# A change to a kernel

A Trainium2 kernel in Tile for eight cores. Each change is traced through the code before it is run; then its result is given, and at the end why.

## The inputs

From the reference program:

~~~python
D_MODEL = 1024
BATCH = 1
SEQ = 256
DEPTH = 2
CTX_LEN = 256
GRID_W = 64
POOL_GROUPS = 4
POOL_WINDOWS = (2, 4, 8, 16)
POOL_GROUP_DIM = 64
POOL_WIDTH = POOL_GROUPS * POOL_GROUP_DIM
NA_HEADS = 4
NA_HEAD_DIM = 64
NA_WIDTH = NA_HEADS * NA_HEAD_DIM
NA_WIN_ROWS = 8
NA_WIN_COLS = 16
NA_QCOLS = 16
NA_KCOLS = NA_QCOLS + NA_WIN_COLS
SGU_GROUPS = 4
SGU_GROUP_DIM = 64
SGU_WIDTH = SGU_GROUPS * SGU_GROUP_DIM
SGU_CHUNK = 128
MLA_HEADS = 4
MLA_Q_RANK = 256
MLA_KV_RANK = 128
MLA_NOPE_DIM = 64
MLA_ROPE_DIM = 32
MLA_V_DIM = 64
MLA_WIDTH = MLA_HEADS * MLA_V_DIM
MLA_SCALE = (MLA_NOPE_DIM + MLA_ROPE_DIM) ** -0.5
ROPE_BASE = 10000.0
ATTN_Q_BLOCK = 128
MIX_WIDTH = POOL_WIDTH + NA_WIDTH + SGU_WIDTH + MLA_WIDTH
IN_A = POOL_WIDTH
IN_B = 3 * NA_WIDTH
IN_C = 2 * SGU_WIDTH
IN_D = MLA_Q_RANK + MLA_KV_RANK + MLA_ROPE_DIM
OFF_B = IN_A
OFF_C = OFF_B + IN_B
OFF_D = OFF_C + IN_C
IN_WIDTH = OFF_D + IN_D
N_EXPERTS = 16
N_EXPERT_GROUPS = 4
TOP_K = 2
D_EXPERT = 256
~~~

The reference program's inputs, by name, type and shape, before any split over the cores:

~~~text
x: bfloat16 [1, 256, 1024]
c: bfloat16 [1, 1024]
ctx: bfloat16 [1, 256, 1024]
c_ctx: bfloat16 [1024]
ada_w: bfloat16 [2, 1024, 6144]
ada_b: bfloat16 [2, 6144]
norm1_g: bfloat16 [2, 1024]
norm2_g: bfloat16 [2, 1024]
w_in: bfloat16 [2, 1024, 1952]
w_out: bfloat16 [2, 1024, 1024]
pool_w: bfloat16 [2, 4, 64, 64]
pool_s: bfloat16 [2, 256]
na_rpb: bfloat16 [2, 4, 15, 31]
sgu_norm_g: bfloat16 [2, 256]
sgu_w: bfloat16 [2, 4, 128, 128]
sgu_b: bfloat16 [2, 4, 128]
mla_q_norm_g: bfloat16 [2, 256]
mla_w_uq: bfloat16 [2, 256, 384]
mla_kv_norm_g: bfloat16 [2, 128]
mla_w_ukv: bfloat16 [2, 128, 512]
router_w: bfloat16 [1024, 16]
router_b: bfloat16 [16]
moe_w_gate: bfloat16 [2, 16, 1024, 256]
moe_w_up: bfloat16 [2, 16, 1024, 256]
moe_w_down: bfloat16 [2, 16, 256, 1024]
final_g: bfloat16 [1024]
~~~

## The kernel

This version passes the check below. Parts that the changes do not touch are left out, as marked.

~~~python
import numpy as np
import ml_dtypes
import concourse.bass as bass
from concourse import mybir
BF = mybir.dt.bfloat16
HF = mybir.dt.float16
F32 = mybir.dt.float32
ACTF = mybir.ActivationFunctionType
ALU = mybir.AluOpType
AX = mybir.AxisListType
G8 = [list(range(8))]
EPS = 1e-6
# ... lines 13 to 66 left out
def kernel(tc, ins, outs):
# ... lines 68 to 74 left out
    cst_d = nc.inline_tensor(cst_np, name="cst_tab")
# ... lines 76 to 79 left out
    V, S, P, T, Y = nc.vector, nc.scalar, nc.gpsimd, nc.tensor, nc.sync
    def act(out, in_, func, **kw):
        return nc.scalar.activation(out=out, in_=in_, func=func, **kw)
    import contextlib
    with contextlib.ExitStack() as es:
        sb = es.enter_context(tc.sbuf_pool(name="sb", bufs=1))
        wk = es.enter_context(tc.sbuf_pool(name="wk", bufs=2))
        pb = es.enter_context(tc.psum_pool(name="pb", bufs=4))
        pz = es.enter_context(tc.psum_pool(name="pz", bufs=4))
        def t_(shape, dt, name, tag=None):
            return sb.tile(shape, dt, name=name, tag=tag) if tag else sb.tile(shape, dt, name=name)
# ... lines 91 to 95 left out
        def big(name):
            return pb.tile([128, 512], F32, name=name, tag="big")
        def small(name):
            return pz.tile([128, 512], F32, name=name, tag="small")
        def after(inst, prev):
# ... lines 101 to 138 stand in the diff
            wt = t_([128, 8, 192], BF, f"wt_{l}")
            W3.append(w3), WT.append(wt)
            for n, (dst, base) in enumerate(((w3[:, :, 0:64], 256), (w3[:, :, 64:128], 1024), (wt[:, :, 128:192], 1280), (wt[:, :, 0:64], 768), (wt[:, :, 64:128], 0))):
                if n == 1 and mid is not None:
                    mid()
                q = Y.dma_start(out=dst, in_=hd(l, base))
# ... lines 145 to 155 stand in the diff
        V.memset(eps[:], EPS)
        lnm = t_([128, 1], F32, "lnm")
        V.memset(lnm[:], -0.5 * float(np.log(96.0)))
        c40 = t_([128, 1], F32, "c40")
        V.memset(c40[:], 40.0)
        psc = pz.tile([128, 2], BF, name="psc", tag="small")
        T.transpose(psc[:], crow[:], idb[0:2, 0:2])
        cT = t_([128, 2], F32, "cT")
        V.tensor_copy(out=cT[:], in_=psc[:])
        ce = t_([128, 2], F32, "ce")
        V.tensor_scalar(out=ce[:], in0=cT[:], scalar1=-80.0, scalar2=None, op0=ALU.max)
        act(ce[:], ce[:], ACTF.Exp, scale=-1.0)
        V.tensor_scalar(out=ce[:], in0=ce[:], scalar1=1.0, scalar2=None, op0=ALU.add)
# ... lines 169 to 179 stand in the diff
        class Modulation:
            def __init__(self, l, c0, c1):
                self.l, self.c0, self.c1, self.n = l, c0, c1, c1 - c0
            def partial(self):
                l, c0, n = self.l, self.c0, self.n
                ps = small("psm")
                for o in range(n):
                    T.matmul(ps[:, 2 * o : 2 * o + 2], ada[l][:, 128 * (c0 + o) : 128 * (c0 + o) + 128], sc[:], start=True, stop=True)
                mine = w_([128, 96], F32, "mine")
                V.tensor_copy(out=mine[:, 0 : 2 * n], in_=ps[:, 0 : 2 * n])
                self.every = every = t_([128, 8, 96], F32, f"ev{l}{c0}", tag="ev")[:, :, 0 : 2 * n]
                with tc.collective(replica_groups=G8, shared_outs=[every], sems=1) as cc:
                    (recv,) = cc.sems
                    inc = cc.remote_dma_broadcast_einops(every, mine[:, 0 : 2 * n], remote_sem=recv, repeat="R p f -> S p R f")
                    cc.wait_inc(recv, inc, acquire=[every])
                    sent.append(cc.last_trigger)
# ... lines 196 to 212 left out
        def bc(ap, n=32):
            return ap.unsqueeze(2).to_broadcast([128, ap.shape[1], n])
        def inv_rms_a(x):
            sq = w_([128, 8, 32], BF, "sq")
            ms = small("ms")
            for hf in range(2):
                act(sq[:, 4 * hf : 4 * hf + 4], x[:, 4 * hf : 4 * hf + 4], ACTF.Square)
# ... lines 220 to 222 left out
        def inv_rms_b(ms):
            lr = w_([128, 32], F32, "lr")
            act(lr[:], ms[:, 0:32], ACTF.Ln, scale=1.0 / 1024, bias=eps[:])
            act(lr[:], lr[:], ACTF.Exp, scale=-0.5)
            return lr[:].unsqueeze(1).to_broadcast([128, 8, 32])
        class Norm:
            def __init__(self, x, a, b):
                self.x, self.a, self.b = x, a, b
            def stats(self):
                self.ms = inv_rms_a(self.x)
                self.t1 = w_([128, 8, 32], F32, "t1")
                V.tensor_tensor(out=self.t1[:], in0=self.x[:], in1=bc(self.a), op=ALU.mult)
                self.lrb = inv_rms_b(self.ms)
# ... lines 236 to 244 stand in the diff
                (recv,) = cc.sems
                inc = cc.remote_dma_broadcast_einops(every[:], hb[:], remote_sem=recv, repeat="R p k t -> S p k R t")
                cc.wait_inc(recv, inc, acquire=[every[:]])
                sent.append(cc.last_trigger)
            return every
        def a2a(out, in_, stream):
            with tc.collective(replica_groups=G8, shared_outs=[out], sems=1, stream=stream) as cc:
                (recv,) = cc.sems
                inc = cc.remote_dma_broadcast_einops(out, in_, remote_sem=recv, rearrange="R p S f -> S p R f")
                cc.wait_inc(recv, inc, acquire=[out])
                sent.append(cc.last_trigger)
        STR = ("lat", "ctx")
        xT = [t_([128, 8, 32], F32, f"xT{v}") for v in range(2)]
        XN, psx = [], []
        def plain(v):
            psx.append(pz.tile([128, 8, 32], BF, name=f"psx{v}", tag="small"))
# ... lines 261 to 280 stand in the diff
        Y.dma_start(out=ukv[:], in_=ins["mla_w_ukv"].rearrange("l p c -> p l c"))
        rope = t_([128, 384], F32, "rope")
        Y.dma_start(out=rope[64:128], in_=rkq_d[bass.ds(s, 1)].rearrange("a p f -> (a p) f"))
        ropek, ropeq = rope[:, 0:256], rope[:, 256:384]
        BA = []
        def load_bias(l):
            ba = t_([128, 2, 4, 64], BF, f"biasa{l}")
            rp = ins["na_rpb"]
            for qr in range(4):
                base = l * 465 + (7 - qr) * 31 + 15 - 63
                src = bass.AP(rp.tensor if hasattr(rp, "tensor") else rp, base, [[1, 64], [31, 4], [1, 64]])
                Y.dma_start(out=ba[64 * (qr % 2) : 64 * (qr % 2) + 64, qr // 2], in_=src)
# ... lines 293 to 300 stand in the diff
                paced(Y.dma_start(out=ada[l][:, c : c + 1024], in_=ins["ada_w"][l, :, c : c + 1024]))
        wo, wg, wu, wd = [], [], [], []
        def load_wo(l):
            o = t_([128, 4, 2, 1024], BF, f"wo{l}")
            src = ins["w_out"][l]
            for hh in range(2):
                for pair, off, base in ((0, 0, 256), (0, 64, 0), (1, 0, 768), (1, 64, 512)):
                    paced(Y.dma_start(out=o[off : off + 64, 2 * hh : 2 * hh + 2, pair, :], in_=src[base + 128 * hh : base + 128 * hh + 128].rearrange("(h p) n -> p h n", p=64)))
            wo.append(o)
        def moe_tiles(l):
            wg.append(t_([128, 2, 8, 256], BF, f"wg{l}", tag="wg"))
            wu.append(t_([128, 2, 8, 256], BF, f"wu{l}", tag="wu"))
            wd.append(t_([128, 2, 2, 1024], BF, f"wd{l}", tag="wd"))
        def load_up(l, e, gate=None):
            for t, nm in ((wg[l], "moe_w_gate"), (wu[l], "moe_w_up")):
                for kk in range(0, 8, 4):
                    q = Y.dma_start(out=t[:, e, kk : kk + 4], in_=ins[nm][l, e].rearrange("(k p) f -> p k f", p=128)[:, kk : kk + 4])
                    if gate is not None:
                        after(q, gate)
                        gate = None
                    paced(q)
# ... lines 322 to 330 left out
        Y.dma_start(out=ws0[:], in_=ins["sgu_w"].rearrange("l g p q -> p (l g) q"))
        smb = t_([4, 64], BF, "smb")
        Y.dma_start(out=smb[0:2], in_=ins["pool_s"][:, :])
        Y.dma_start(out=smb[2:4], in_=ins["sgu_norm_g"][:, :])
        band = t_([128, 2, 128], HF, "band")
        Y.dma_start(out=band[:], in_=band_d[bass.ds(pid, 1)].rearrange("a (k p) f -> p (a k) f", p=128))
        poolw = t_([64, 2, 64], BF, "poolw")
        Y.dma_start(out=poolw[:], in_=ins["pool_w"].rearrange("l g c d -> c (l g) d"))
        sgub = t_([128, 2, 128], BF, "sgub")
        Y.dma_start(out=sgub[64:128], in_=ins["sgu_b"].rearrange("l g q -> g l q").to_broadcast([64, 2, 128]))
# ... lines 341 to 344 left out
        Y.dma_start(out=rw0[:], in_=ins["router_w"].rearrange("(k p) e -> p k e", p=128))
        Y.dma_start(out=rb0[:], in_=ins["router_b"][:].unsqueeze(0).to_broadcast([64, 16]))
        moe_tiles(0)
        load_up(0, 0)
        mod_a.finish()
        pfill = small("fill")
        for _ in range(6):
# ... lines 352 to 360 stand in the diff
        rb = t_([64, 16], F32, "rb")
        def small_tables():
            pss_ = pz.tile([128, 4], BF, name="pssm", tag="small")
            T.transpose(pss_[64:128], smb[:], idb[0:4, 0:4])
            V.tensor_copy(out=sm[64:128], in_=pss_[64:128])
            pst = pz.tile([128, 256], BF, name="pst", tag="small")
            for l in range(2):
                T.transpose(pst[:, 128 * l : 128 * l + 128], ws0[:, l], idb)
            V.tensor_copy(out=wsT[:].rearrange("p l q -> p (l q)"), in_=pst[:])
        def make_bias(l):
            bo = t_([128, 256], BF, f"biaso{l}")
            pfl = pb.tile([128, 2, 4, 64], F32, name=f"pfl{l}", tag="big")
# ... lines 373 to 379 left out
        KEY = {}
        def keyset(l):
            KEY[l] = dict(
                kna=w_([64, 512], HF, "kna"), kml=w_([96, 512], HF, "kml"),
                vml=w_([128, 4, 64], HF, "vml"), tok=w_([128, 4, 128], HF, "tok"))
        QRY = {}
        class InProj:
# ... lines 387 to 390 left out
            def nat(self, k):
                return self.hl[:, k].rearrange("p r t -> p (r t)")
            def halve(self):
                self.hown = hown = w_([128, 8, 128], HF, "hown")
                V.tensor_copy(out=hown[:].rearrange("p k (r t) -> p k r t", t=16), in_=self.hl[:, :, :, bass.ds(s * 16, 16)])
            def ckv(self):
                l, v = self.l, self.v
                self.pa = pa = big("pa")
                for k in range(8):
                    T.matmul(pa[:, 0:256], W4[l][:, k, 256:384], self.nat(k), start=(k == 0), stop=(k == 7))
                self.sqk = w_([128, 256], BF, "sqk")
                act(self.sqk[:], pa[:, 0:256], ACTF.Square)
                self.ckg = w_([128, 256], HF, "ckg")
                if v == 0:
                    act(self.ckg[:], pa[:, 0:256], ACTF.Copy, scale=gqk[:, 4 + l : 5 + l])
                else:
                    V.tensor_scalar(out=self.ckg[:], in0=pa[:, 0:256], scalar1=gqk[:, 4 + l : 5 + l], scalar2=None, op0=ALU.mult)
            def cq(self):
                l = self.l
                hown = self.hown
                self.pc = pc = big("pc")
                for j in range(2):
                    for k in range(8):
                        T.matmul(pc[:, 128 * j : 128 * j + 128], W4[l][:, k, 128 * j : 128 * j + 128], hown[:, k, :], start=(k == 0), stop=(k == 7))
                self.sqq = w_([128, 256], BF, "sqq")
                act(self.sqq[:], pc[:, 0:256], ACTF.Square)
                self.cqg = w_([128, 2, 128], HF, "cqg")
# ... lines 418 to 434 stand in the diff
                T.matmul(pn[:, 0:256], ones[:], sqk[:], start=True, stop=True)
                for j in range(2):
                    T.matmul(pn[:, 256 + j : 257 + j], sqk[:, 128 * j : 128 * j + 128], ones[:, 0:1], start=True, stop=True)
                rk = w_([128, 258], F32, "rk")
                act(rk[:], pn[:, 0:258], ACTF.Ln, scale=1.0 / 128, bias=eps[:])
                act(rk[:], rk[:], ACTF.Exp, scale=-0.5)
                pu = small("pu")
                T.matmul(pu[0:64, 0:256], ukv[:, l, 0:64], ckg[:], start=True, stop=True)
                for j in range(2):
                    T.matmul(pu[:, 256 + 64 * j : 320 + 64 * j], ckg[:, 128 * j : 128 * j + 128], ukv[:, l, 64:128], start=True, stop=True)
# ... lines 445 to 451 stand in the diff
                act(self.qna[:], pc[0:64, 256:384], ACTF.Copy, scale=0.125)
            def q_ml(self):
                l, v, sqq, cqg = self.l, self.v, self.sqq, self.cqg
                pq = small("pq")
                for j in range(2):
                    T.matmul(pq[:, 0:128], ones[:], sqq[:, 128 * j : 128 * j + 128], start=(j == 0), stop=(j == 1))
                for j in range(2):
                    T.matmul(pq[:, 128:256], uq[:, 2 * l + j, :], cqg[:, j], start=(j == 0), stop=(j == 1))
                rq = w_([128, 128], F32, "rq")
                act(rq[:], pq[:, 0:128], ACTF.Ln, scale=1.0 / 256, bias=eps[:])
                act(rq[:], rq[:], ACTF.Exp, scale=-0.5, bias=lnm[:])
                self.qml = qml = w_([96, 128], HF, "qml")
                if v == 0:
                    V.tensor_tensor(out=qml[0:64], in0=pq[0:64, 128:256], in1=rq[0:64], op=ALU.mult)
                    rtq = w_([128, 128], F32, "rtq")
                    V.tensor_tensor(out=rtq[64:128], in0=rq[64:128], in1=ropeq[64:128], op=ALU.mult)
# ... lines 468 to 473 left out
            def sgu(self):
                l, pc, hown = self.l, self.pc, self.hown
                for k in range(8):
                    T.matmul(pc[:, 384:448], hown[:, k, :], WT[l][:, k, 128:192], start=(k == 0), stop=(k == 7))
                xs = t_([128, 192], F32, f"gx{l}{self.v}", tag=f"gx")
                V.tensor_scalar(out=xs[:], in0=pc[:, 256:448], scalar1=-7.5, scalar2=None, op0=ALU.max)
                self.xs = xs
            def gelu(self, step):
# ... lines 482 to 502 left out
            def tok(self, pool):
                l, v, K = self.l, self.v, self.K
                pk = small("pk")
                n = 128 if pool else 64
                for j in range(2):
                    for k in range(8):
                        T.matmul(pk[:, 128 * j : 128 * j + n], self.nat(k)[:, 128 * j : 128 * j + 128], WT[l][:, k, 0:n], start=(k == 0), stop=(k == 7))
                act(K["tok"][:, 2 * v : 2 * v + 2, 0:n], pk[:, 0:256].rearrange("p (j c) -> p j c", j=2)[:, :, 0:n], ACTF.Copy)
        def st(ap):
            return ap.rearrange("p (r t) -> p r t", t=16)
        class Attend:
# ... lines 514 to 516 left out
            def scores(self, ps):
# ... lines 518 to 525 left out
                nm, rs = w4_([128, 1], F32, "nm"), w4_([128, 1], F32, "rs")
# ... lines 527 to 530 left out
            def diag(self):
                rs = self.rs
                V.reciprocal(out=rs[:], in_=rs[:])
                self.dg = w4_([128, 128], HF, "dg")
                V.tensor_scalar(out=self.dg[:], in0=idb, scalar1=rs[:], scalar2=None, op0=ALU.mult)
            def turn(self):
                n = self.n
                pt = big("psT")
                for j in range(n // 128):
                    T.matmul(pt[:, 128 * j : 128 * j + 128], self.pr[:, 128 * j : 128 * j + 128], self.dg[:], start=True, stop=True)
                self.pts = pts = w_([128, 512], HF, "pts")
                half = n // 2
                act(pts[:, 0:half], pt[:, 0:half], ACTF.Copy)
                V.tensor_copy(out=pts[:, half:n], in_=pt[:, half:n])
            def values(self, dst):
                po = small("po")
                nt = self.n // 128
                for j in range(nt):
                    T.matmul(po[0:64, 0:128], self.vt[:, (self.c0 // 128) + j, 0:64], self.pts[:, 128 * j : 128 * j + 128], start=(j == 0), stop=(j == nt - 1))
                V.tensor_copy(out=dst, in_=st(po[0:64, 0:128]))
        BIAS = {}
        class Mix:
            def __init__(self, l, v, I):
                self.l, self.v, self.I = l, v, I
                K = KEY[l]
# ... lines 556 to 558 left out
            def dst(self, pair, off):
                return self.ml[off : off + 64, :, pair, :]
            def pool(self):
                l, v, K = self.l, self.v, KEY[self.l]
                self.pd = pd = small("pd")
                for hf in range(2):
                    T.matmul(pd[0:64, 0:128], K["tok"][:, 2 * v + hf, 64:128], band[:, hf, :], start=(hf == 0), stop=(hf == 1))
                self.dT = w_([64, 128], HF, "dT")
                act(self.dT[:], pd[0:64, 0:128], ACTF.Copy)
            def pool2(self):
                l, pd = self.l, self.pd
                T.matmul(pd[64:128, 128:256], poolw[:, l], self.dT[:], start=True, stop=True)
                V.tensor_scalar(out=self.dst(0, 64), in0=st(pd[64:128, 128:256]), scalar1=sm[64:128, l : l + 1], scalar2=None, op0=ALU.mult)
            def gating(self):
                l = self.l
                pm = small("pm")
                T.matmul(pm[64:128, 0:128], self.I.vg[:], wsT[:, l], start=True, stop=True)
                mx = w_([128, 128], F32, "mx")
                V.scalar_tensor_tensor(out=mx[64:128], in0=pm[64:128, 0:128], scalar=sm[64:128, 2 + l : 3 + l], in1=sgub[64:128, l], op0=ALU.mult, op1=ALU.add)
                V.tensor_tensor(out=self.dst(1, 64), in0=st(mx[64:128]), in1=st(self.I.ge[64:128, 0:128]), op=ALU.mult)
# ... lines 579 to 582 left out
        def gated_add(x, ps, gate):
            tg = w_([128, 4, 32], F32, "tg")
            V.tensor_tensor(out=tg[:], in0=ps.rearrange("p (m t) -> p m t", t=32), in1=bc(gate), op=ALU.mult)
            V.tensor_tensor(out=x, in0=x, in1=tg[:], op=ALU.add)
# ... lines 587 to 593 stand in the diff
                for hf in range(2):
                    pw = small(f"pwo{hf}")
                    for m in range(4 * hf, 4 * hf + 4):
                        i = 0
                        for hh in range(4):
                            for pair in range(2):
                                T.matmul(pw[:, 32 * (m % 4) : 32 * (m % 4) + 32], wo[l][:, hh, pair, 128 * m : 128 * m + 128], mrv[:, hh, pair], start=(i == 0), stop=(i == 7))
# ... lines 601 to 613 stand in the diff
                for k in range(8):
                    T.matmul(pl[0:32, 0:16], self.h2f[:, k, :], rw[:, k, :], start=(k == 0), stop=(k == 7))
                V.tensor_scalar(out=dst, in0=pl[0:32, 0:16], scalar1=-87.0, scalar2=None, op0=ALU.max)
        def route(scr, n):
            def g_(shape, name):
                return w_([64] + shape, F32, name)[0:n]
            act(scr, scr, ACTF.Exp, scale=-1.0)
            V.tensor_scalar(out=scr, in0=scr, scalar1=1.0, scalar2=None, op0=ALU.add)
            V.reciprocal(out=scr, in_=scr)
            bs = g_([4, 2, 2], "bs")
            V.tensor_tensor(out=bs.rearrange("p g a b -> p (g a b)"), in0=scr, in1=rb[0:n], op=ALU.add)
# ... lines 625 to 627 left out
            t1, t2, t3 = g_([4], "tt1"), g_([4], "tt2"), g_([4], "tt3")
# ... lines 629 to 644 left out
            dgt = t_([64, 16, 32], HF, f"dgt{n}", tag="dgt")
            for v in range(n // 32):
                r = slice(32 * v, 32 * v + 32)
                V.tensor_tensor(out=dgt[r], in0=self_[r].unsqueeze(2).to_broadcast([32, 16, 32]),
                                in1=idb[r, r].unsqueeze(1).to_broadcast([32, 16, 32]), op=ALU.mult)
            return dgt
        def route_send(dgt, nv):
            gsnd = t_([128, 8, 2, 64], HF, f"gsnd{nv}", tag="gsnd")
            for v in range(nv):
                r = slice(32 * v, 32 * v + 32)
                pg = small("pgb")
                T.matmul(pg[:], ones[r, :], dgt[r].rearrange("p e t -> p (e t)"), start=True, stop=True)
                act(gsnd[:, :, v], pg[:].rearrange("p (r f) -> p r f", r=8), ACTF.Copy)
            grc = t_([128, 8, 2, 64], HF, f"grc{nv}", tag="grc")
            f = 64 * nv
            if nv == 2:
                a2a(grc[:].rearrange("p r v f -> p r (v f)"), gsnd[:].rearrange("p r v f -> p r (v f)"), None)
            else:
                a2a(grc[:, :, 0], gsnd[:, :, 0], None)
            return [grc[:, :, v] for v in range(nv)]
# ... lines 665 to 673 stand in the diff
            def gate(self):
                self.G = self.mm(wg[self.l], "pg")
            def silu(self):
                se = w_([128, 512], F32, "sil")
                act(se[:], self.G[:], ACTF.Relu, bias=c40[:])
                act(se[:], se[:], ACTF.Exp, scale=-1.0, bias=c40[:])
# ... lines 680 to 687 stand in the diff
            def weigh(self, grc):
                e = self.e
                V.tensor_tensor(out=self.hid[:, 2 * e : 2 * e + 2, :].rearrange("p f (r t) -> p f r t", t=32), in0=self.sg[:].rearrange("p (f r t) -> p f r t", f=2, t=32),
                                in1=grc[:, :, 32 * e : 32 * e + 32].unsqueeze(1).to_broadcast([128, 2, 8, 32]), op=ALU.mult)
        def moe_down(l, v, hid):
            ys = [t_([128, 8, 4, 32], BF, f"ys{i}_{l}{v}", tag=f"ys{i}") for i in range(2)]
            yr = [t_([128, 8, 128], BF, f"yr{i}_{l}{v}", tag=f"yr{i}") for i in range(2)]
            with tc.collective(replica_groups=G8, shared_outs=[yr[0][:], yr[1][:]], sems=2, stream=STR[v]) as cc:
                for half in range(2):
                    for mp in range(2):
                        py2 = big("py2")
                        for mi in range(2):
                            m = 4 * half + 2 * mp + mi
                            for j in range(4):
                                T.matmul(py2[:, 256 * mi : 256 * mi + 256], wd[l][:, j // 2, j % 2, 128 * m : 128 * m + 128], hid[:, j, :], start=(j == 0), stop=(j == 3))
                        dsty = ys[half][:, :, 2 * mp : 2 * mp + 2, :].rearrange("p r m t -> p m r t")
                        srcy = py2[:].rearrange("p (m r t) -> p m r t", m=2, t=32)
                        if mp == 0:
                            act(dsty, srcy, ACTF.Copy)
                        else:
                            V.tensor_copy(out=dsty, in_=srcy)
                    inc = cc.remote_dma_broadcast_einops(yr[half][:], ys[half][:].rearrange("p r m t -> p r (m t)"), remote_sem=cc.sems[half], rearrange="R p S f -> S p R f")
                    cc.wait_inc(cc.sems[half], inc, acquire=[yr[half][:]])
            return yr
        def resid(l, v, yr):
            gate = modv(l, 5, v)
            for half in range(2):
                pys = small("pys")
                for r in range(8):
                    T.matmul(pys[:, 0:128], idb, yr[half][:, r, :], start=(r == 0), stop=(r == 7))
                k = slice(4 * half, 4 * half + 4)
                gated_add(xT[v][:, k], pys[:, 0:128], gate[:, k])
        def modulated(v):
            hl = t_([128, 8, 8, 32], HF, f"h1_0{v}", tag=f"h1{v}")
            for k in range(8):
                d = hl[:, k].rearrange("p r t -> p (r t)")
                x_ = XN[v][:, k].rearrange("p r t -> p (r t)")
                if k in (1, 4, 6):
                    act(d, x_, ACTF.Identity, scale=A1[0][:, k, v : v + 1], bias=MOD[0][:, k, v : v + 1])
                else:
                    V.tensor_scalar(out=d, in0=x_, scalar1=A1[0][:, k, v : v + 1], scalar2=MOD[0][:, k, v : v + 1], op0=ALU.mult, op1=ALU.add)
            return hl
        def hid_(l, v):
            return w_([128, 4, 256], BF, "hid")
        keyset(0)
# ... lines 733 to 806 stand in the diff
        m1.gating()
        m1.na.values(m1.dst(0, 0))
        mr1 = m1.send()
# ... lines 810 to 903 stand in the diff
        hal0 = o0.send()
# ... lines 905 to 922 stand in the diff
        resid(1, 0, yr0)
        x = xT[0]
        sq = w_([128, 8, 32], BF, "sq")
        tf = w_([128, 8, 32], HF, "tf")
        for hf in range(2):
            k = slice(4 * hf, 4 * hf + 4)
            act(sq[:, k], x[:, k], ACTF.Square)
            V.tensor_tensor(out=tf[:, k], in0=x[:, k], in1=bc(vec[:, 128 + 4 * hf : 132 + 4 * hf]), op=ALU.mult)
        ms = small("msf")
        po = [big("pof") for _ in range(2)]
        for k in range(8):
            T.matmul(ms[0:32, 0:1], sq[:, k, :], ones[:, 0:1], start=(k == 0), stop=(k == 7))
        for k in range(8):
            T.matmul(po[k // 4][0:32, 128 * (k % 4) : 128 * (k % 4) + 128], tf[:, k, :], idb, start=True, stop=True)
        fr = w_([32, 1], F32, "fr")
        act(fr[:], ms[0:32, 0:1], ACTF.Ln, scale=1.0 / 1024, bias=eps[0:32])
        act(fr[:], fr[:], ACTF.Exp, scale=-0.5)
        fin = t_([64, 1024], BF, "fin", tag="xrow")[0:32]
        act(fin[:, 0:512], po[0][0:32], ACTF.Copy, scale=fr[:])
        V.tensor_scalar(out=fin[:, 512:1024], in0=po[1][0:32], scalar1=fr[:], scalar2=None, op0=ALU.mult)
        fall = [t_([128, (12, 8)[i], 512], BF, f"fall{i}", tag=("ada", "wd")[i])[0:32, 0:8] for i in range(2)]
        with tc.collective(replica_groups=G8, shared_outs=fall, sems=2, stream="lat") as cc:
            for i in range(2):
                inc = cc.remote_dma_broadcast_einops(fall[i], fin[:, 512 * i : 512 * i + 512], remote_sem=cc.sems[i], repeat="R p f -> S p R f")
# ... lines 947 to 950 left out
~~~

## The check

Each version is built for the chip and then run in the instruction-level simulator with its race detector on. The run must end, and the outputs must be finite and agree with the reference within bounds. A version can fail by a data race, a semaphore race, a deadlock, NaN or inf, wrong values, a read of memory that it has not written, or a refusal by the build. The simulator fills memory that was never written with NaN and refuses most reads of bytes that still belong to an earlier tile. Tile gives a tile its slot at its first write; tiles of one tag take their slots in the order in which the code first writes them, while other ready work may be reordered; a deadlock over slots is found when the kernel is built.

## Change 1, to the kernel above

~~~diff
--- before.py
+++ after.py
@@ -101,38 +101,39 @@
             tc.add_manual_dep(inst.ins, prev.ins.name, mybir.DependencyInfo(mybir.DependencyClass.Sync, mybir.DependencyReason.DATA), reason="load pacing")
         es.enter_context(tc.manual_schedule(engines={mybir.EngineType.PE, mybir.EngineType.DVE, mybir.EngineType.Activation, mybir.EngineType.SP}))
         crow = t_([2, 128], BF, "crow")
+        cst = t_([128, 512], BF, "cst")
+        xrow = t_([64, 1024], BF, "xrow", tag="xrow")
+        ada = [t_([128, 6144], BF, "ada0", tag="ada")]
+        vr1 = t_([96, 128], BF, "vr1")
+        vr2 = t_([40, 128], BF, "vr2")
+        g_r = t_([6, 128], BF, "g_r")
         S.dma_start(out=crow[0:1], in_=ins["c"][:, :])
         Y.dma_start(out=crow[1:2], in_=ins["c_ctx"][:].unsqueeze(0))
-        cst = t_([128, 512], BF, "cst")
-        Y.dma_start(out=cst[:, 0:128], in_=cst_d[:, 0:128])
+        S.dma_start(out=cst[:, 0:128], in_=cst_d[:, 0:128])
         idb, flip, mask = cst[:, 0:128], cst[:, 128:256], cst[:, 256:512]
-        xrow = t_([64, 1024], BF, "xrow", tag="xrow")
-        for i, nm in enumerate(("x", "ctx")):
+        def load_rows(i, nm):
             Y.dma_start(
                 out=xrow[32 * i : 32 * i + 32],
                 in_=ins[nm][0].rearrange("(s r t) d -> s r t d", s=2, r=8)[:, bass.ds(pid, 1)].rearrange("s r t d -> (s r) t d"),
             )
-        ada = [t_([128, 6144], BF, "ada0", tag="ada")]
+        load_rows(0, "x")
         Y.dma_start(out=ada[0][:, 0:2048], in_=ins["ada_w"][0, :, 0:2048])
-        vr1 = t_([96, 128], BF, "vr1")
+        load_rows(1, "ctx")
         S.dma_start(out=vr1[:], in_=ins["ada_b"].rearrange("l (m p) -> (l m) p", p=128))
-        vr2 = t_([40, 128], BF, "vr2")
-        S.dma_start(out=vr2[0:16], in_=ins["norm1_g"].rearrange("l (m p) -> (l m) p", p=128))
-        S.dma_start(out=vr2[16:32], in_=ins["norm2_g"].rearrange("l (m p) -> (l m) p", p=128))
-        S.dma_start(out=vr2[32:40], in_=ins["final_g"].rearrange("(m p) -> m p", p=128))
-        g_r = t_([6, 128], BF, "g_r")
-        S.dma_start(out=g_r[0:4], in_=ins["mla_q_norm_g"].rearrange("l (j p) -> (l j) p", p=128))
-        S.dma_start(out=g_r[4:6], in_=ins["mla_kv_norm_g"][:, :])
         W4, W1, W3, WT = [], [], [], []
         def hd(l, base):
             w = ins["w_in"][l].rearrange("(k p) c -> p k c", p=128)
             return w[:, :, base : base + 256].rearrange("p k (g c) -> p k g c", g=4)[:, :, bass.ds(h, 1), :].rearrange("p k g c -> p k (g c)")
-        def load_win_a(l):
+        def load_win_a(l, mid=None):
             w = ins["w_in"][l].rearrange("(k p) c -> p k c", p=128)
             w4 = t_([128, 8, 416], BF, f"w4_{l}")
             w1 = t_([128, 8, 128], BF, f"w1_{l}")
             W4.append(w4), W1.append(w1)
-            r = [Y.dma_start(out=w4[:, 4 * i : 4 * i + 4], in_=w[:, 4 * i : 4 * i + 4, 1536:1952]) for i in range(2)]
+            r = []
+            for i in range(2):
+                r.append(Y.dma_start(out=w4[:, 4 * i : 4 * i + 4], in_=w[:, 4 * i : 4 * i + 4, 1536:1952]))
+                if i == 0 and mid is not None:
+                    mid()
             return r + [Y.dma_start(out=w1[:, :, 0:64], in_=hd(l, 512))]
         def load_win_b(l, mid=None):
             w3 = t_([128, 8, 128], BF, f"w3_{l}")
@@ -145,11 +146,17 @@
                 if l:
                     paced(q)
         def rope_cols(l):
-            V.tensor_copy(out=W1[l][:, :, 64:96], in_=W4[l][:, :, 384:416])
+            P.tensor_copy(out=W1[l][:, :, 64:96], in_=W4[l][:, :, 384:416])
             for j in range(4):
-                V.tensor_copy(out=W1[l][:, :, 96 + 8 * j : 104 + 8 * j], in_=W4[l][:, :, 384 + 8 * (j ^ 1) : 392 + 8 * (j ^ 1)])
+                P.tensor_copy(out=W1[l][:, :, 96 + 8 * j : 104 + 8 * j], in_=W4[l][:, :, 384 + 8 * (j ^ 1) : 392 + 8 * (j ^ 1)])
         sent = []
-        win_a = load_win_a(0)
+        def vectors():
+            Y.dma_start(out=vr2[0:16], in_=ins["norm1_g"].rearrange("l (m p) -> (l m) p", p=128))
+            Y.dma_start(out=vr2[16:32], in_=ins["norm2_g"].rearrange("l (m p) -> (l m) p", p=128))
+            Y.dma_start(out=vr2[32:40], in_=ins["final_g"].rearrange("(m p) -> m p", p=128))
+            Y.dma_start(out=g_r[0:4], in_=ins["mla_q_norm_g"].rearrange("l (j p) -> (l j) p", p=128))
+            Y.dma_start(out=g_r[4:6], in_=ins["mla_kv_norm_g"][:, :])
+        win_a = load_win_a(0, vectors)
         ones = t_([128, 128], BF, "ones")
         V.memset(ones[:], 1.0)
         eps = t_([128, 1], F32, "eps")
@@ -169,11 +176,7 @@
         V.reciprocal(out=ce[:], in_=ce[:])
         sc = t_([128, 2], HF, "sc")
         V.tensor_tensor(out=sc[:], in0=cT[:], in1=ce[:], op=ALU.mult)
-        psv = pz.tile([128, 96 + 40], BF, name="psv", tag="small")
-        T.transpose(psv[:, 0:96], vr1[:], idb[0:96, 0:96])
-        T.transpose(psv[:, 96:136], vr2[:], idb[0:40, 0:40])
         vec = t_([128, 136], F32, "vec")
-        V.tensor_copy(out=vec[:], in_=psv[:])
         MOD = [t_([128, 48, 2], F32, f"mod{l}") for l in range(2)]
         A1 = [t_([128, 8, 2], F32, f"a1_{l}") for l in range(2)]
         A2 = [t_([128, 8, 2], F32, f"a2_{l}") for l in range(2)]
@@ -236,9 +239,10 @@
             def apply(self, out_h, out_f=None):
                 t1 = self.t1
                 V.tensor_tensor(out=t1[:], in0=t1[:], in1=self.lrb, op=ALU.mult)
-                V.tensor_tensor(out=out_h[:], in0=t1[:], in1=bc(self.b), op=ALU.add)
+                ready = V.tensor_tensor(out=out_h[:], in0=t1[:], in1=bc(self.b), op=ALU.add)
                 if out_f is not None:
                     V.tensor_tensor(out=out_f[:], in0=t1[:], in1=bc(self.b), op=ALU.add)
+                return ready
         def gather_h(hb, name, tag, stream):
             every = t_([128, 8, 8, 32], HF, "hall" + name, tag=tag)
             with tc.collective(replica_groups=G8, shared_outs=[every[:]], sems=1, stream=stream) as cc:
@@ -261,20 +265,24 @@
             for k in range(8):
                 T.transpose(psx[v][:, k, :], xrow[32 * v : 32 * v + 32, 128 * k : 128 * k + 128], idb[32 * v : 32 * v + 32, 32 * v : 32 * v + 32])
             lrb = inv_rms_b(inv_rms_a(psx[v]))
+            act(xT[v][:], psx[v][:], ACTF.Copy)
             xb = w_([128, 8, 32], HF, "hb")
-            V.tensor_tensor(out=xb[:], in0=psx[v][:], in1=lrb, op=ALU.mult)
+            ready.append(V.tensor_tensor(out=xb[:], in0=psx[v][:], in1=lrb, op=ALU.mult))
             XN.append(gather_h(xb, f"x{v}", f"hg{v}", STR[v]))
+        ready = []
         plain(0)
         mod_a.partial()
         plain(1)
+        psv = pz.tile([128, 96 + 40], BF, name="psv", tag="small")
+        T.transpose(psv[:, 0:96], vr1[:], idb[0:96, 0:96])
+        T.transpose(psv[:, 96:136], vr2[:], idb[0:40, 0:40])
+        V.tensor_copy(out=vec[:], in_=psv[:])
         psmb = pz.tile([128, 6], BF, name="psgb", tag="small")
         T.transpose(psmb[:], g_r[:], idb[0:6, 0:6])
-        for v in range(2):
-            V.tensor_copy(out=xT[v][:], in_=psx[v][:])
         gqk = t_([128, 6], F32, "gqk")
         V.tensor_copy(out=gqk[:], in_=psmb[:])
-        after(win_a[1], sent[0])
-        after(win_a[2], sent[2])
+        after(win_a[1], ready[0])
+        after(win_a[2], ready[1])
         u0 = t_([128, 4, 96], BF, "uq0")
         Y.dma_start(out=u0[:], in_=ins["mla_w_uq"].rearrange("l (j p) c -> p (l j) c", p=128))
         ukv = t_([128, 2, 128], BF, "ukv")
@@ -293,8 +301,8 @@
             BA.append(ba)
         bulk = []
         def paced(inst):
-            if len(bulk) >= 3:
-                after(inst, bulk[-3])
+            if len(bulk) >= 4:
+                after(inst, bulk[-4])
             bulk.append(inst)
         def load_ada(l, c0, c1):
             for c in range(c0, c1, 1024):
@@ -352,9 +360,9 @@
             T.matmul(pfill[:], ones[:], ada[0][:, 0:512], start=True, stop=True)
         uq = t_([128, 4, 128], BF, "uq")
         def query_tables():
-            V.tensor_copy(out=uq[:, :, 0:96], in_=u0[:])
+            P.tensor_copy(out=uq[:, :, 0:96], in_=u0[:])
             for b in range(4):
-                V.tensor_copy(out=uq[:, :, 96 + 8 * b : 104 + 8 * b], in_=u0[:, :, 64 + 8 * (b ^ 1) : 72 + 8 * (b ^ 1)])
+                P.tensor_copy(out=uq[:, :, 96 + 8 * b : 104 + 8 * b], in_=u0[:, :, 64 + 8 * (b ^ 1) : 72 + 8 * (b ^ 1)])
         sm = t_([128, 4], F32, "sm")
         wsT = t_([128, 2, 128], BF, "wsT")
         rw = t_([128, 8, 16], F32, "rw")
@@ -418,17 +426,18 @@
                 for j in range(2):
                     V.tensor_scalar(out=self.cqg[:, j], in0=pc[:, 128 * j : 128 * j + 128], scalar1=gqk[:, 2 * l + j : 2 * l + j + 1], scalar2=None, op0=ALU.mult)
             def keys_na(self):
-                l, v, K, c, pa = self.l, self.v, self.K, self.c, self.pa
+                l, v, K, c = self.l, self.v, self.K, self.c
+                pa_ = big("pb_")
                 for k in range(8):
-                    T.matmul(pa[:, 256:512], W1[l][:, k, :], self.nat(k), start=(k == 0), stop=(k == 7))
-                act(K["kna"][:, c], pa[0:64, 256:512], ACTF.Copy)
+                    T.matmul(pa_[:, 256:512], W1[l][:, k, :], self.nat(k), start=(k == 0), stop=(k == 7))
+                act(K["kna"][:, c], pa_[0:64, 256:512], ACTF.Copy)
                 if v == 0:
                     r1, r2 = (w_([128, 256], F32, "se") for i in range(2))
-                    V.tensor_tensor(out=r1[64:96], in0=pa[64:96, 256:512], in1=ropek[64:96], op=ALU.mult)
-                    V.tensor_tensor(out=r2[64:96], in0=pa[96:128, 256:512], in1=ropek[96:128], op=ALU.mult)
+                    V.tensor_tensor(out=r1[64:96], in0=pa_[64:96, 256:512], in1=ropek[64:96], op=ALU.mult)
+                    V.tensor_tensor(out=r2[64:96], in0=pa_[96:128, 256:512], in1=ropek[96:128], op=ALU.mult)
                     P.tensor_tensor(out=K["kml"][64:96, c], in0=r1[64:96], in1=r2[64:96], op=ALU.add)
                 else:
-                    V.tensor_copy(out=K["kml"][64:96, c], in_=pa[64:96, 256:512])
+                    V.tensor_copy(out=K["kml"][64:96, c], in_=pa_[64:96, 256:512])
             def keys_ml(self):
                 l, v, K, c, sqk, ckg = self.l, self.v, self.K, self.c, self.sqk, self.ckg
                 pn = small("pn")
@@ -445,7 +454,8 @@
                 V.tensor_tensor(out=K["kml"][0:64, c], in0=pu[0:64, 0:256], in1=rk[0:64, 0:256], op=ALU.mult)
                 V.tensor_tensor(out=K["vml"][:, 2 * v : 2 * v + 2], in0=pu[:, 256:384].rearrange("p (j c) -> p j c", j=2), in1=rk[:, 256:258].unsqueeze(2).to_broadcast([128, 2, 64]), op=ALU.mult)
             def q_na(self):
-                l, pc, hown = self.l, self.pc, self.hown
+                l, hown = self.l, self.hown
+                self.pc = pc = big("pd_")
                 for k in range(8):
                     T.matmul(pc[:, 256:384], W3[l][:, k, :], hown[:, k, :], start=(k == 0), stop=(k == 7))
                 self.qna = w_([64, 128], HF, "qna")
@@ -587,7 +597,7 @@
         class Owner:
             def __init__(self, l, v, mr):
                 self.l, self.v, self.mr = l, v, mr
-            def project(self):
+            def project(self, mid=None):
                 l, v = self.l, self.v
                 mrv = self.mr[:].rearrange("p (s h) a t -> p h a s t", s=2)
                 gate = modv(l, 2, v)
@@ -601,13 +611,15 @@
                                 i += 1
                     k = slice(4 * hf, 4 * hf + 4)
                     gated_add(xT[v][:, k], pw[:, 0:128], gate[:, k])
+                if mid is not None:
+                    mid()
                 self.norm = Norm(xT[v], A2[l][:, :, v], modv(l, 3, v))
                 self.norm.stats()
             def send(self):
                 v = self.v
                 h2b = w_([128, 8, 32], HF, "h2b")
                 self.h2f = w_([128, 8, 32], F32, "h2f")
-                self.norm.apply(h2b, self.h2f)
+                self.ready = self.norm.apply(h2b, self.h2f)
                 return gather_h(h2b, f"2{self.l}{v}", f"hg{v}", STR[v])
             def logits(self, dst):
                 pl = small("plg")
@@ -665,9 +677,9 @@
         class Up:
             def __init__(self, l, hal2, e, hid):
                 self.l, self.h, self.e, self.hid = l, hal2, e, hid
-            def mm(self, w, name):
-                ps = big(name)
-                for f in range(2):
+            def mm(self, w, name, ps=None, fs=range(2)):
+                ps = big(name) if ps is None else ps
+                for f in fs:
                     for k in range(8):
                         T.matmul(ps[:, 256 * f : 256 * f + 256], w[:, self.e, k, 128 * f : 128 * f + 128], self.h[:, k].rearrange("p r t -> p (r t)"), start=(k == 0), stop=(k == 7))
                 return ps
@@ -680,8 +692,8 @@
                 act(se[:], se[:], ACTF.Ln, bias=1.0)
                 self.sg = w_([128, 512], BF, "sg")
                 act(self.sg[:], se[:], ACTF.Exp, scale=-1.0)
-            def up(self):
-                self.U = self.mm(wu[self.l], "pu_")
+            def up(self, fs=range(2)):
+                self.U = self.mm(wu[self.l], "pu_", None if 0 in fs else self.U, fs)
             def mul(self):
                 V.tensor_tensor(out=self.sg[:], in0=self.G[:], in1=self.sg[:], op=ALU.mult)
                 V.tensor_tensor(out=self.sg[:], in0=self.U[:], in1=self.sg[:], op=ALU.mult)
@@ -733,74 +745,72 @@
         i0 = InProj(0, 0, modulated(0))
         i0.ckv()
         i0.halve()
+        rope_cols(0)
+        query_tables()
         i0.cq()
-        rope_cols(0)
         i1 = InProj(0, 1, modulated(1))
         i0.keys_na()
-        query_tables()
+        i1.ckv()
         i0.keys_ml()
         i0.q_ml()
-        i1.ckv()
         i1.keys_na()
         i0.q_na()
+        i1.keys_ml()
         BIAS[0] = make_bias(0)
         m0 = Mix(0, 0, i0)
         m0.na.scores(big("psS")[:])
-        i1.keys_ml()
+        i0.sgu()
         m0.mla.scores(big("psS")[:])
-        i0.sgu()
+        i0.tok(True)
+        m0.na.diag()
         i0.gelu(0)
         i0.gelu(1)
-        m0.na.diag()
+        i1.tok(True)
+        m0.na.turn()
         m0.mla.diag()
-        i0.tok(True)
-        i1.tok(True)
+        m0.mla.turn()
+        small_tables()
+        m0.pool()
         i0.gelu(2)
         i0.gelu(3)
-        small_tables()
-        m0.na.turn()
-        m0.pool()
-        m0.mla.turn()
+        m0.na.values(m0.dst(0, 0))
         i0.gelu(4)
-        m0.na.values(m0.dst(0, 0))
+        mod_b = Modulation(0, 16, 48)
+        mod_b.partial()
+        m0.mla.values(m0.dst(1, 0))
         m0.pool2()
         m0.gating()
-        m0.mla.values(m0.dst(1, 0))
         mr0 = m0.send()
         i1.halve()
         i1.cq()
-        mod_b = Modulation(0, 16, 48)
-        mod_b.partial()
         i1.q_ml()
-        i1.q_na()
         mod_b.finish()
         o0 = Owner(0, 0, mr0)
-        o0.project()
+        o0.project(i1.q_na)
         hal0 = o0.send()
-        load_up(0, 1, sent[-1])
+        load_up(0, 1, o0.ready)
         load_down(0)
         m1 = Mix(0, 1, i1)
-        psc_ = big("psS")
-        m1.mla.scores(psc_[:, 0:256])
-        m1.na.scores(psc_[:, 256:512])
+        m1.mla.scores(big("psS")[:, 0:256])
+        m1.na.scores(big("psS")[:, 0:256])
         i1.sgu()
         i1.gelu(0)
+        i1.gelu(1)
+        m1.mla.diag()
+        m1.na.diag()
         V.tensor_copy(out=rw[:], in_=rw0[:])
         V.tensor_copy(out=rb[:], in_=rb0[:])
         scr = w_([64, 16], F32, "scr")
-        i1.gelu(1)
-        m1.mla.diag()
-        m1.na.diag()
         i1.gelu(2)
         i1.gelu(3)
         i1.gelu(4)
+        m1.mla.turn()
+        m1.na.turn()
+        m1.pool()
         o0.logits(scr[0:32])
         hid0, hid1 = hid_(0, 0), hid_(0, 1)
         u0_ = Up(0, hal0, 0, hid0)
         u1_ = Up(0, hal0, 1, hid0)
-        m1.mla.turn()
-        m1.na.turn()
-        m1.pool()
         u0_.gate()
         m1.mla.values(m1.dst(1, 0))
         m1.pool2()
@@ -810,94 +820,94 @@
         u0_.silu()
         u0_.up()
         u1_.gate()
+        u0_.mul()
         o1 = Owner(0, 1, mr1)
-        o1.project()
+        o1.project(lambda: u1_.up((0,)))
         hal1 = o1.send()
+        u1_.up((1,))
+        u1_.silu()
         ada.append(t_([128, 6144], BF, "ada1", tag="ada"))
         load_ada(1, 0, 6144)
-        after(bulk[-6], sent[-1])
+        after(bulk[-6], o1.ready)
         load_bias(1)
         for i in load_win_a(1):
             paced(i)
         load_win_b(1)
         load_wo(1)
-        u0_.mul()
-        u1_.silu()
-        u1_.up()
         o1.logits(scr[32:64])
         dgt = route(scr[:], 64)
         u1_.mul()
         v0_ = Up(0, hal1, 0, hid1)
         v1_ = Up(0, hal1, 1, hid1)
         v0_.gate()
-        gr = route_send(dgt, 2)
         v0_.silu()
         v0_.up()
-        u0_.weigh(gr[0])
-        u1_.weigh(gr[0])
-        yr0 = moe_down(0, 0, hid0)
+        gr = route_send(dgt, 2)
         v0_.mul()
-        v0_.weigh(gr[1])
         mod_c = Modulation(1, 0, 48)
         mod_c.partial()
         v1_.gate()
         v1_.silu()
         v1_.up()
         BIAS[1] = make_bias(1)
+        u0_.weigh(gr[0])
+        u1_.weigh(gr[0])
+        yr0 = moe_down(0, 0, hid0)
+        v1_.mul()
+        v0_.weigh(gr[1])
+        v1_.weigh(gr[1])
         rope_cols(1)
         keyset(1)
         mod_c.finish()
-        v1_.mul()
-        v1_.weigh(gr[1])
+        yr1 = moe_down(0, 1, hid1)
         resid(0, 0, yr0)
-        yr1 = moe_down(0, 1, hid1)
         n0 = Norm(xT[0], A1[1][:, :, 0], modv(1, 0, 0))
         n0.stats()
         hb = w_([128, 8, 32], HF, "hb")
         n0.apply(hb)
         H0 = gather_h(hb, "10", "h10", "lat")
-        i0 = InProj(1, 0, H0)
-        i0.ckv()
-        i0.halve()
-        i0.cq()
         resid(0, 1, yr1)
         n1 = Norm(xT[1], A1[1][:, :, 1], modv(1, 0, 1))
         n1.stats()
         hb = w_([128, 8, 32], HF, "hb")
-        n1.apply(hb)
+        ready.append(n1.apply(hb))
         H1 = gather_h(hb, "11", "h11", "ctx")
         moe_tiles(1)
-        load_up(1, 0, sent[-1])
+        load_up(1, 0, ready[-1])
         load_up(1, 1)
         load_down(1)
+        i0 = InProj(1, 0, H0)
+        i1 = InProj(1, 1, H1)
+        i0.ckv()
+        i0.halve()
+        i0.cq()
         i0.keys_na()
         i0.keys_ml()
         i0.q_ml()
         i0.q_na()
+        i1.ckv()
+        i1.keys_na()
+        i1.keys_ml()
+        m0 = Mix(1, 0, i0)
+        m0.na.scores(big("psS")[:])
         i0.sgu()
+        m0.mla.scores(big("psS")[:])
+        i0.tok(True)
+        m0.na.diag()
         i0.gelu(0)
-        i0.tok(True)
         i0.gelu(1)
+        i1.tok(False)
+        m0.na.turn()
+        m0.mla.diag()
+        m0.mla.turn()
+        m0.pool()
         i0.gelu(2)
         i0.gelu(3)
+        m0.na.values(m0.dst(0, 0))
         i0.gelu(4)
-        m0 = Mix(1, 0, i0)
-        i1 = InProj(1, 1, H1)
-        i1.ckv()
-        i1.keys_na()
-        m0.na.scores(big("psS")[:])
-        i1.keys_ml()
-        m0.mla.scores(big("psS")[:])
-        i1.tok(False)
-        m0.na.diag()
-        m0.pool()
+        m0.mla.values(m0.dst(1, 0))
+        m0.pool2()
         m0.gating()
-        m0.na.turn()
-        m0.mla.diag()
-        m0.pool2()
-        m0.mla.turn()
-        m0.na.values(m0.dst(0, 0))
-        m0.mla.values(m0.dst(1, 0))
         mr0 = m0.send()
         o0 = Owner(1, 0, mr0)
         o0.project()
@@ -905,18 +915,18 @@
         scr = w_([64, 16], F32, "scr")
         o0.logits(scr[0:32])
         dgt = route(scr[0:32], 32)
-        gr = route_send(dgt, 1)
         hid0 = hid_(1, 0)
         u0_ = Up(1, hal0, 0, hid0)
         u1_ = Up(1, hal0, 1, hid0)
         u0_.gate()
         u0_.silu()
         u0_.up()
+        gr = route_send(dgt, 1)
+        u0_.mul()
         u1_.gate()
-        u0_.mul()
         u1_.silu()
+        u1_.up()
         u0_.weigh(gr[0])
-        u1_.up()
         u1_.mul()
         u1_.weigh(gr[0])
         yr0 = moe_down(1, 0, hid0)
~~~

### Trace

1. Hunks in order.
   - Start-up: `cst` now loads on the ACT queue, rows load separately, and `vectors()` moves into `load_win_a`.
   - `rope_cols` and `query_tables` copies go from `V` to `P` (W1, W4, uq, u0).
   - `psv` (tag "small") and the write of `vec` move behind `plain(1)`.
   - `Norm.apply` returns an instruction. `plain` writes `xT` on ACT and appends to `ready`. The `after` gates use `ready`.
   - `paced` depth goes from 3 to 4.
   - `keys_na` takes its own bank `pb_`, and `q_na` takes `pd_` (tag "big", 4 slots).
   - `project(mid)`, `mm(ps, fs)` and `up(fs)` split the up matmul.
   - Main sequence: layers 0 and 1 are reordered, including the silu, weigh, route_send and moe_down order.

2. Start-up loads. `ready[0]` needs `xrow[0:32]` and `idb`. `load_rows(0, "x")` precedes `win_a[1]` on SP, and `cst` sits on ACT before any ACT compute. Does `after(win_a[1], ready[0])` make a cycle? SP stops at `win_a[1]`. What stands before it on SP is both row loads, `ada[0][:, 0:2048]`, `win_a[0]` and the five vector loads. `ready[0]` and `ready[1]` use only rows, tables and constants; the partial between them uses `ada[0]`. `mod_a`'s column range is left out. On the printed lines there is no cycle.

3. `vec` and `gqk`. `vec` is written after `plain(1)`. `plain` and `partial` do not read `vec` in their printed lines, and `gqk` comes afterwards. `psx[v]` is read by Square, by `act(xT[v][:], psx[v][:], ACTF.Copy)` and by the multiply, all inside `plain`, so its slot frees earlier than before.

4. Pool copies. W1, W4, uq and u0 are all SBUF tiles made by `t_`. The Trainium skill's PSUM page forbids GpSimd only PSUM operands, and none appears here. Tile adds the waits between DMA, Pool and PE. W1 columns 64:128 are written by `rope_cols(0)` before `i0.keys_na()`, and uq by `query_tables()` before `i0.q_ml()`. Closed.

5. New banks. Does `sgu` read bytes in the new `pd_` that nobody wrote? `q_na` writes `pc[:, 256:384]` and `sgu` writes `pc[:, 384:448]`, both on 128 partitions, then reads `pc[:, 256:448]`. `q_na` precedes `sgu` for i0 and i1; i1's is the `mid` of `o0.project`. All columns are covered. `cq` keeps its old `pc` only for `sqq` and `cqg`, whose reads stand inside `cq`.

6. "big" slots, layer 0: pa, pc, pb_, pa(i1), then pb_(i1) takes a slot freed by i0's `ckg`. pd_(i0) follows after `cqg`, then pfl, psS and psS. `sgu` frees pd_ before the two `psT`. Later pd_(i1) plus two psS makes three live. No fifth live tile appears.

7. Split up. `u1_.up((0,))` makes a bank, and `u1_.up((1,))` passes `self.U`. The second group's `start=True` clears bits over the bank, but the first group is already complete, and the PSUM page says only bits are cleared, not data. The result is intact.

8. "big" slots in `moe_down(0, 0, hid0)`: v1_'s G and U are live, since `v1_.mul()` now follows. That leaves two slots for four `py2` tiles. The old code held v0_'s G and U in the same way. Each py2 is read at once, and slots come from a free pool, so two suffice.

9. The tag "sg". `silu` does `self.sg = w_([128, 512], BF, "sg")` and writes it with `act(self.sg[:], se[:], ACTF.Exp, scale=-1.0)`. The pool is `wk`, `bufs=2`. The body of `w_` is left out; a separate `w4_` exists for names such as "rs" and "dg", so `w_` is taken as the pool's plain two slots. The last reader of a `sg` is `weigh`: `in0=self.sg[:]...`.
   New order of first writes: u0_.silu (sg 1), u1_.silu (sg 2), v0_.silu (sg 3), v1_.silu (sg 4). Then come `u0_.weigh(gr[0])` and `u1_.weigh(gr[0])`.

10. Does sg 3 find a slot? It needs sg 1 released, so `u0_.weigh(gr[0])` must have run on DVE. That reads `gr[0]`, which `route_send` produces: `act(gsnd[:, :, v], pg[:]...)` on ACT, then `a2a`. The new code has `v0_.silu()`, `v0_.up()`, then `gr = route_send(dgt, 2)`. `manual_schedule` names Activation, so ACT keeps code order. ACT stops at v0_'s `self.sg` write, and the `gsnd` copies stand behind it on the same queue. Hence: sg 3 waits for `u0_.weigh`, which waits for `gr`, which waits for `gsnd`, which waits for ACT to pass sg 3. That is a closed cycle.

11. Was the old order different? It had `v0_.gate()`, `gr = route_send(dgt, 2)`, `v0_.silu()`. The `gsnd` copies stood ahead of sg 3 on ACT, so the exchange finished, `u0_.weigh` ran on DVE, and sg 3 got its slot. In addition, v1_.silu came after both u weighs, and `v0_.weigh` preceded it. Two slots were enough there, which resolves why the earlier version passes.

12. A second closure: DVE also orders `v0_.mul()` before `u0_.weigh`, and `v0_.mul` writes `self.sg` after reading v0_'s sg 3. So DVE cannot reach `u0_.weigh` until sg 3 exists. Even without the ACT order, DVE's order alone closes the loop: sg 3 → `u0_.weigh` → `v0_.mul` → sg 3. A third slot would still leave sg 4 waiting, since v1_.silu also stands before the weighs and needs sg 2 or a fourth slot. It would hold ACT only: `gsnd` would already be ahead of it, so the two-slot case is what decides.

13. Remaining places. The "sil" tiles are consumed inside `silu`. "hid" has hid0 and hid1 live, two tiles. In layer 1 only two `sg` are live before the weighs, and `u1_.silu` takes a slot freed by layer 0. The layer 1 keys of both streams precede `m0.na.scores`. `load_up(0, 1, o0.ready)`, `after(bulk[-6], o1.ready)` and `load_up(1, 0, ready[-1])` wait on DVE instructions that do not depend on those loads. Their earlier SP work is already issued. No further fault appears.

14. Weighing. The `sg` cycle depends on no timing: it follows from code order on ACT and DVE with two slots, and it is found while slots are assigned at the build, before any value is computed. The only reservation is the unprinted body of `w_`; four slots for "sg" would remove it. The forecast is a deadlock over slots.

Verdict before the run: it deadlocks (chance of passing: 9 in 100).

### Result

The version deadlocked.

~~~text
concourse.bass_interp.DeadlockException: Deadlock detected!
Tile yr0_01_1420 (needed by I-1422, InstRemoteDMABroadcastHostgenTriggerAnt from kernel.py::707) is waiting for a slot of tag 'yr0' of pool 'sb' (bufs=1); all of that tag's slots are held by yr0_00_1352.
Tile yr1_01_1421 (needed by I-1422, InstRemoteDMABroadcastHostgenTriggerAnt from kernel.py::707) is waiting for a slot of tag 'yr1' of pool 'sb' (bufs=1); all of that tag's slots are held by yr1_00_1353.
Tile sg_1214 (needed by I-1215, InstActivation from kernel.py::82) is waiting for a slot of tag 'sg' (without tag= or offset=, a tile's tag is its name) of pool 'wk' (bufs=2); all of that tag's slots are held by sg_1116, sg_958.
Tile pfl1_1344 (needed by I-1345, InstMatmult from kernel.py::381) is waiting for a slot of tag 'big' of pool 'pb' (bufs=4); all of that tag's slots are held by pg_1193, pg_1303, pu__1216, pu__1326.
If the tiles on a line above must be live at the same time, raise bufs= for their tag or give some of them another tag.
Core 0, ins I-1236, InstActivation from kernel.py::82 deadlocked waiting for instruction I-1215, InstActivation from kernel.py::82 to start in instruction I-1236
Core 0, ins I-1239, InstActivation from kernel.py::82 deadlocked waiting for instruction I-1236, InstActivation from kernel.py::82 to start in instruction I-1239
Core 0, ins I-1243, InstRemoteDMABroadcastHostgenTriggerAnt from kernel.py::257 deadlocked waiting for instruction I-1236, InstActivation from kernel.py::82 to complete in instruction I-1243
Core 0, ins I-1243, InstRemoteDMABroadcastHostgenTriggerAnt from kernel.py::257 deadlocked waiting for instruction I-1239, InstActivation from kernel.py::82 to complete in instruction I-1243
Core 0, ins I-1244, InstRemoteWaitInc from kernel.py::258 deadlocked waiting for instruction I-1243, InstRemoteDMABroadcastHostgenTriggerAnt from kernel.py::257 to complete in instruction I-1244
[cut]
~~~

## Trying a fix

Steps 10 and 12 found it: sg_1214, written by I-1215, is the third sg, while sg_958 and sg_1116 await weighing; I-1236 and I-1239 are the gsnd copies behind it and I-1243 the trigger. Four products need storage before weighing; hid already has room for each.

~~~diff
--- before.py
+++ after.py
@@ -697,8 +697,8 @@
             def mul(self):
                 V.tensor_tensor(out=self.sg[:], in0=self.G[:], in1=self.sg[:], op=ALU.mult)
-                V.tensor_tensor(out=self.sg[:], in0=self.U[:], in1=self.sg[:], op=ALU.mult)
+                V.tensor_tensor(out=self.hid[:, 2 * self.e : 2 * self.e + 2, :].rearrange("p f n -> p (f n)"), in0=self.U[:], in1=self.sg[:], op=ALU.mult)
             def weigh(self, grc):
                 e = self.e
-                V.tensor_tensor(out=self.hid[:, 2 * e : 2 * e + 2, :].rearrange("p f (r t) -> p f r t", t=32), in0=self.sg[:].rearrange("p (f r t) -> p f r t", f=2, t=32),
+                V.tensor_tensor(out=self.hid[:, 2 * e : 2 * e + 2, :].rearrange("p f (r t) -> p f r t", t=32), in0=self.hid[:, 2 * e : 2 * e + 2, :].rearrange("p f (r t) -> p f r t", t=32),
                                 in1=grc[:, :, 32 * e : 32 * e + 32].unsqueeze(1).to_broadcast([128, 2, 8, 32]), op=ALU.mult)
         def moe_down(l, v, hid):
~~~

Each sg now ends at mul; u0_.mul and u1_.mul precede v0_.silu and v1_.silu, so two slots suffice and no space is added. The product keeps its dtype and order, and weigh multiplies in place. hid0 and hid1 fill two slots earlier. yr0_01 and yr1_01 still wait for resid(0, 0), but its PE reads need only the second moe_down's matmuls, not its trigger. A fault hidden behind this one is the main risk. Chance of passing: 73 in 100.

The patched version passed the check.

The run confirms that ending each `sg` at `mul` opens the loop, and that the yr0, yr1 and pfl1 waits needed no edit; the version was not run on a chip. The patch cures the fault for the check. It keeps the new order and adds no slot, but `hid` is live earlier. The forecast's "need only the second moe_down's matmuls" is false: those reads also need the first exchange's data. Its two `hid` slots rest on the left-out `w_`.

## Why change 1 failed

A slot is freed only after its tile's last access, here its last reader, and with two slots the third `sg` needs the first one's reader. That reader was `weigh`, which needs `gr`. The cycle comes from `bufs=2` and from `manual_schedule`, which keeps ACT and DVE in code order.

Before change 1, `gr = route_send(dgt, 2)` stood before `v0_.silu()`, and both u weighs stood before `v0_.mul()`. Each of these guarded one of the two loops.

On a chip. The build stops while the instructions are being ordered, so no program exists and nothing reaches a chip.

The trace in hindsight. The cause reached is the real one. Steps 9, 10 and 12 decided it.

Step 2 is false in "What stands before it on SP is both row loads": `crow[1:2]` is also loaded there by `Y.dma_start`; the conclusion holds.

Step 12 is false in "needs sg 2 or a fourth slot": with three slots, sg 1, freed by `u0_.weigh`, would serve sg 4.

Step 13 passed over the single-slot tags 'yr0' and 'yr1', although `moe_down(0, 1, hid1)` now precedes `resid(0, 0, yr0)`. The printed lines close no cycle there, and the patched version passed with that order unchanged.

Step 9's two slots rested on the left-out `w_`; "bufs=2" settles that doubt and step 14's reservation.

To carry over. When a reorder moves a tile's first write ahead of an earlier same-tag tile's last reader, or ahead of what that reader needs, list that tag's live tiles up to their last readers. Check that no slot's release needs work that waits for that first write, through its data or through the order of a queue.
